# A change to a kernel

A Trainium2 kernel in raw Bass. Each change is traced through the code before it is run; then its result is given, and at the end why.

## The inputs

From the reference program:

~~~python
D_MODEL = 1024
BATCH = 1
SEQ = 256
DEPTH = 1
N_MEM = 256
EPS = 1e-5
NEG = -1e30
BIG = 1e30
N_HEADS_A = 8
N_KV_A = 2
HG_A = N_HEADS_A // N_KV_A
DH_A = 64
CMP_BLOCK = 32
CMP_STRIDE = 16
SUB_PER_CMP = CMP_BLOCK // CMP_STRIDE
SLC_BLOCK = 64
SUB_PER_SLC = SLC_BLOCK // CMP_STRIDE
N_SEL = 16
WINDOW = 512
PHI_HIDDEN = 128
Q_BLOCK = 64
N_HEADS_B = 4
DH_B = 128
CONV_K = 4
CHUNK = 64
NSA_Q = N_HEADS_A * DH_A
NSA_KV = N_KV_A * DH_A
NSA_GATES = 3 * N_HEADS_A
M_INNER = N_HEADS_B * DH_B
IN_COLS = NSA_Q + 6 * NSA_KV + NSA_GATES + 2 * M_INNER + 2 * N_HEADS_B + 2 * D_MODEL
N_HEADS_X = 4
DH_X = D_MODEL // N_HEADS_X
N_EXPERTS = 32
TOP_K = 4
D_FF = D_MODEL
SWIGLU_LIMIT = 7.0
SWIGLU_ALPHA = 1.702
MOE_BLOCK = 256
kernel_name = 'hybrid_nsa_mlstm_moe_block'
~~~

The reference program's inputs, by name, type and shape:

~~~text
x: float32 [1, 256, 1024]
mem: float32 [1, 256, 1024]
g_mix: float32 [1, 1024]
w_in: float32 [1, 1024, 4384]
pe_cmp_k: float32 [1, 32, 64]
pe_cmp_v: float32 [1, 32, 64]
w_phi1_k: float32 [1, 2048, 128]
w_phi2_k: float32 [1, 128, 64]
w_phi1_v: float32 [1, 2048, 128]
w_phi2_v: float32 [1, 128, 64]
w_conv: float32 [1, 4, 512]
b_conv: float32 [1, 512]
w_q_m: float32 [1, 4, 128, 128]
w_k_m: float32 [1, 4, 128, 128]
w_v_m: float32 [1, 4, 128, 128]
b_i: float32 [1, 4]
b_f: float32 [1, 4]
mh_gain: float32 [1, 512]
skip_m: float32 [1, 512]
w_up_a: float32 [1, 512, 1024]
w_up_b: float32 [1, 512, 1024]
w_o_mix: float32 [1, 1024, 1024]
g_x: float32 [1, 1024]
g_mem: float32 [1, 1024]
w_q_x: float32 [1, 1024, 1024]
w_k_x: float32 [1, 1024, 1024]
w_v_x: float32 [1, 1024, 1024]
w_o_x: float32 [1, 1024, 1024]
g_ffn: float32 [1, 1024]
w_router: float32 [1, 1024, 32]
b_router: float32 [1, 32]
w_gu: float32 [1, 32, 1024, 2048]
b_gu: float32 [1, 32, 2048]
w_down: float32 [1, 32, 1024, 1024]
b_down: float32 [1, 32, 1024]
g_final: float32 [1024]
~~~

## The kernel

This version passes the check below. Parts that the changes do not touch are left out, as marked.

~~~python
from contextlib import ExitStack
import concourse.bass as bass
from concourse import mybir
F32 = mybir.dt.float32
I32 = mybir.dt.int32
ALU = mybir.AluOpType
ACT = mybir.ActivationFunctionType
AX = mybir.AxisListType
P = 128
T = 256
TT = T // P
D = 1024
C = D // P
EPS = 1e-5
NEG = -1e30
HA, DA = 8, 64
PAIRS = HA // 2
CMP_BLOCK, CMP_STRIDE = 32, 16
NCMP = T // CMP_STRIDE - 1
CW = 16
HM, DM = 4, 128
HX = 4
NE, TOPK = 32, 4
SLOTS = 64
MORE = T // SLOTS - 1
NBLK = NE + T * TOPK // SLOTS - 1
BCOL = 48
# ... lines 28 to 34 left out
GW = XM0 - KW0
GCOL = GW + 2 * HM
R_MIX, R_X, R_MEM, R_FFN, R_BC, R_WC, R_GAIN, R_SKIP, R_PEK, R_PEV = 0, 8, 16, 24, 32, 36, 52, 56, 64, 96
SLOT_N = 6
# ... lines 39 to 45 stand in the diff
DMAS = {"kwg": 2, "phik": 2, "phiv": 2}
EXPERT_PIECES = ["gu0", "gu1", "gu2", "gu3", "dn0", "dn1"]
HEADS = 5
FILL = [("ga", n) for n in range(4)] + [("gb", n) for n in range(4)] + \
       [("kx", n) for n in range(4)] + [("vx", n) for n in range(4)]
# ... lines 51 to 57 stand in the diff
            g += [f"ta{h - 1}", f"tb{h - 1}"]
        if h < HA:
            g += [f"sc{h}_0", f"sc{h}_1"] + filler_names(h)[:1]
# ... lines 61 to 76 left out
    for h in range(1, HX):
        g += [f"pt{h}", f"ox{h - 1}"]
    g += [f"ox{HX - 1}"]
# ... lines 80 to 86 stand in the diff
        at[name] = (b, uses[b])
        uses[b] += 1
    return at
AT = placed_groups()
YB = 0
GBK, UBK, XBK, ZBK = 4, 5, 6, 7
def program(nc, A, out):
    ctx = ExitStack()
    with ctx:
        def sb(name, shape, dt=F32):
            return ctx.enter_context(nc.sbuf_tensor(name, shape, dt))
        def sem(name):
            return ctx.enter_context(nc.semaphore(name))
        ps = ctx.enter_context(nc.psum_tensor("ps", [P, BANKS, 512], F32))
        ring = sb("ring", [P, SLOT_N, SLOT_W])
        r_x = sb("r_x", [P, TT * D])
        r_odd = [sb(f"r_odd{j}", [P, SLOT_W]) for j in range(4)]
        r_gbx = sb("r_gbx", [P, 1672 + SLOT_W])
        r_odd.append(r_gbx[:, 1672:1672 + SLOT_W])
        r_at, r_mem = r_odd[0][:, 0:TT * D], r_odd[0][:, TT * D:SLOT_W]
        r_tp, r_hT = r_odd[1][:, 0:2 * HM * T], r_odd[1][:, 2 * HM * T:SLOT_W]
# ... lines 108 to 111 left out
        r_gb = r_gbx[:, 0:C * T]
# ... lines 113 to 117 left out
        r_p = r_tp[:, HM * T:2 * HM * T]
        r_dm = sb("r_dm", [P, 2 * 2 * T])
        kskw = r_at[:, 0:4 * T].rearrange("p (b g t) -> p b g t", b=2, g=2)
        vsvw = r_at[:, 4 * T:6 * T].rearrange("p (b t e) -> p b t e", b=2, t=TT)
        kcvc = r_at[:, 6 * T:8 * T].rearrange("p (b t) -> p b t", b=2)
# ... lines 123 to 138 left out
        def small(n):
            small_at[0] += n
            assert small_at[0] <= 512
            return sm[:, small_at[0] - n:small_at[0]]
        ss, msq, std, rstd = small(8), small(8), small(8), small(8)
# ... lines 144 to 157 left out
        hst = small(8)
        brow = small(NE)
        cst2 = small(16)
        lnm = small(8)
# ... lines 162 to 167 stand in the diff
        mem_tok = r_mem.rearrange("p (t d) -> p t d", t=TT)
        vx = mem_tok
        xs = r_xs.rearrange("p (t d) -> p t d", t=TT)
        mqk = r_xs.rearrange("p (h k t) -> p h k t", h=HM, k=2)
        hT = r_hT.rearrange("p (c t) -> p c t", c=C)
# ... lines 173 to 186 left out
        gmix = kcvc[0:C, 0, 0:P]
        so = r_so.rearrange("p (t d) -> p t d", t=TT)
        xm = r_xm.rearrange("p (h t) -> p h t", h=HM)
# ... lines 190 to 192 left out
        hs = r_tmp.rearrange("p (t h e) -> p t h e", t=TT, h=HM)
        blocks = r_dm[:, 0:2 * CMP_BLOCK * NCMP].rearrange("p (k s j) -> p k s j", k=2, s=CMP_BLOCK)
# ... lines 195 to 200 stand in the diff
        junk = {"mix": r_hT, "mem": r_memT, "x": r_xs, "ffn": r_xs}
        lg = r_gb[:, 0:64].rearrange("p (t e) -> p t e", t=TT)
        lgm = r_gb[:, 64:128].rearrange("p (t e) -> p t e", t=TT)
        top = r_gb[:, 128:144].rearrange("p (t e) -> p t e", t=TT)
        mask = r_gb[:, 144:208].rearrange("p (t e) -> p t e", t=TT)
        gexp = r_gb[:, 208:272].rearrange("p (t e) -> p t e", t=TT)
        gate = r_gb[:, 272:336].rearrange("p (t e) -> p t e", t=TT)
        gsum = r_gb[:, 336:340]
# ... lines 209 to 211 left out
        cnt = r_gb[0:NE, 864:865]
# ... lines 213 to 215 left out
        rank = r_gb[0:NE, 928:928 + MORE]
# ... lines 217 to 224 left out
        lge = r_gb[:, 1608:1672].rearrange("p (t e) -> p t e", t=TT)
        pos_b = r_kx[:, 1536:1536 + TT * BCOL].rearrange("p (t b) -> p t b", t=TT)
        gate_b = r_kx[:, 1536 + TT * BCOL:1536 + 2 * TT * BCOL].rearrange("p (t b) -> p t b", t=TT)
# ... lines 228 to 231 left out
        gfin = r_xmc[:, 0:D]
        odd_slot = [r_odd[j].rearrange("p (k n) -> p k n", k=2 if j < 4 else 4) for j in range(HEADS)]
# ... lines 234 to 242 left out
        placeg = r_dm[:, 256:512].rearrange("p (t s) -> p t s", t=TT)
        scat = r_dm[:, 512:768]
        loaded = [sem(f"loaded{i}") for i in range(SLOT_N)]
        freed = [sem(f"freed{i}") for i in range(SLOT_N)]
# ... lines 247 to 253 stand in the diff
        odd_freed = [sem(f"odd_freed{j}") for j in range(HEADS)]
        consts, p_chain = sem("consts"), sem("p_chain")
        v_chain, a_chain = sem("v_chain"), sem("a_chain")
        sq_done, msq_ready = sem("sq_done"), sem("msq_ready")
        std_ready, xs_ready = sem("std_ready"), sem("xs_ready")
        gate_e, blk_ready, gelu_in = sem("gate_e"), sem("blk_ready"), sem("gelu_in")
        gelu_e, gelu_done = sem("gelu_e"), sem("gelu_done")
        fabs_ready, softp_ready = sem("fabs_ready"), sem("softp_ready")
        rows_ready, em_done = sem("rows_ready"), sem("em_done")
        conv_ready, silu_e, xc_ready = sem("conv_ready"), sem("silu_e"), sem("xc_ready")
        cm_in, cm_e, cm_done = sem("cm_in"), sem("cm_e"), sem("cm_done")
        s_max, s_exp = sem("s_max"), sem("s_exp")
        s_fac, s_prob = sem("s_fac"), sem("s_prob")
# ... lines 267 to 273 stand in the diff
        g_limited, sig_done, h_ready = sem("g_limited"), sem("sig_done"), sem("h_ready")
# ... lines 275 to 282 stand in the diff
        for n, name in enumerate(PIECES):
            s = n % SLOT_N
            dmas[s] += DMAS.get(name, 1)
            slot_of[name], need[name] = s, 16 * dmas[s]
        eslot = {name: (len(PIECES) + j) % SLOT_N for j, name in enumerate(EXPERT_PIECES)}
        def bank(name):
            return ps[:, AT[name][0], :]
        def drained_of(eng, name):
            b, turn = AT[name]
            eng.wait_ge(drained[b], turn + 1)
        def filled_of(eng, name):
            b, turn = AT[name]
            eng.wait_ge(filled[b], turn + 1)
        def is_block(i, n):
            return isinstance(i, int) and i == n
        def wslot(name, rows_, width):
            return ring[:, slot_of[name], 0:rows_ * width].rearrange("p (c n) -> p c n", c=rows_)
# ... lines 300 to 302 left out
        gu_dram = A["w_gu"].rearrange("l e (j p k) n -> (l e) j p k n", k=2, p=P)
        dn_dram = A["w_down"].rearrange("l e (j p k) n -> (l e) j p k n", k=4, p=P)
        more = slice(NE, NE + 16)
# ... lines 306 to 315 stand in the diff
                if n >= SLOT_N:
                    filled_of(sp, LAST_USE[PIECES[n - SLOT_N]])
                w8 = wslot(name, C, 512)
# ... lines 319 to 327 left out
                elif name in ("phik", "phiv"):
                    w = wslot(name, CMP_BLOCK, P)
                    src = A["w_phi1_" + name[-1]][0].rearrange("(s d) n -> d s n", d=DA)
# ... lines 331 to 383 left out
            def odd_half(e, j, k):
                sp.dma_start(odd_slot[j][:, k], gu_dram[e, j][:, k]).then_inc(odd_loaded[j], 16)
            def odd_piece(e, j):
                sp.dma_start(odd_slot[j], gu_dram[e, j] if j < 4 else dn_dram[e, j - 4]).then_inc(odd_loaded[j], 16)
            def odd_heads(p):
                for j in range(HEADS):
                    sp.wait_ge(odd_freed[j], p)
                    odd_piece(p * 2 + 1, j)
            def even_heads(p):
                for j in range(HEADS):
                    sp.wait_ge(freed[eslot[EXPERT_PIECES[j]]], p)
                    expert_piece(p * 2, j)
            def others(i):
                for j in range(HEADS, 6):
                    sp.wait_ge(freed[eslot[EXPERT_PIECES[j]]], i)
                    expert_piece(i, j)
# ... lines 400 to 407 left out
            odd_piece(1, 4)
            filled_of(sp, "ox3")
# ... lines 410 to 416 stand in the diff
            even_heads(1)
            others(1)
            for p in (1, 2):
# ... lines 420 to 422 left out
                others(p * 2 + 1)
            with sp.Fori(3, NE // 2 - 1) as p:
                others(p * 2)
# ... lines 426 to 434 stand in the diff
            drained_of(sp, "meta")
            nblk = sp.value_load(cnt_i[0:1, 0:1], min_val=NE, max_val=NBLK)
            with sp.If(nblk > NE):
                with sp.Fori(NE, nblk) as i:
                    e = sp.value_load(cnt_i[0:1, bass.ds(i - (NE - 1), 1)], min_val=0, max_val=NE - 1)
                    for j in range(6):
# ... lines 441 to 449 stand in the diff
            def link(ins):
                count[0] += 1
                ins.then_inc(p_chain, 1)
                pool.wait_ge(p_chain, count[0])
# ... lines 454 to 462 left out
            link(pool.affine_select(out=ident[:], in_=ident[:], compare_op=ALU.not_equal, fill=1.0, base=0,
                                    pattern=[[-1, P]], channel_multiplier=1))
            pool.affine_select(out=causal[:, P:T], in_=causal[:, P:T], compare_op=ALU.is_ge, fill=NEG, base=0,
# ... lines 466 to 471 stand in the diff
                last = pool.affine_select(out=mmaskc[:, t], in_=ones[:, 0:CW], compare_op=ALU.is_ge, fill=0.0,
                                          base=P * t - (CMP_BLOCK - 1), pattern=[[-CMP_STRIDE, CW]],
                                          channel_multiplier=1)
# ... lines 475 to 482 left out
            for q in range(4):
                link(pool.affine_select(out=blksel4[:, 0:NE], in_=blksel4[:, 0:NE], compare_op=ALU.not_equal, fill=1.0,
                                        base=-q * NE, pattern=[[-1, NE]], channel_multiplier=1))
            pool.affine_select(out=strict, in_=ones[:], compare_op=ALU.is_gt, fill=0.0, base=0,
                               pattern=[[1, T]], channel_multiplier=-1).then_inc(consts, 1)
        @block.scalar
        def _(act):
            count = [0]
            def link(ins):
                count[0] += 1
                ins.then_inc(a_chain, 1)
                act.wait_ge(a_chain, count[0])
            def squares(n, name, src, prefix=None):
                for t in range(TT):
                    if prefix:
                        drained_of(act, f"{prefix}0_{t}")
                        drained_of(act, f"{prefix}1_{t}")
                    nc.scalar.activation(junk[name][:, t * D:(t + 1) * D], src[:, t], ACT.Square,
                                         accum_out=ss[:, 2 * n + t:2 * n + t + 1]).then_inc(sq_done, 1)
                act.wait_ge(msq_ready, n + 1)
                nc.scalar.activation(std[:, 2 * n:2 * n + 2], msq[:, 2 * n:2 * n + 2], ACT.Sqrt).then_inc(std_ready, 1)
            def gained(name, dst, g0, n):
                filled_of(act, name)
                b, _ = AT[name]
                for j in range(2):
                    last = nc.scalar.activation(dst[:, 2 * n + j], bank(name)[:, j * T:(j + 1) * T], ACT.Copy,
                                                scale=vT[:, g0 + 2 * n + j:g0 + 2 * n + j + 1])
                last.then_inc(drained[b], 1)
            def copy(name, dst, src, func=ACT.Copy, **kw):
                filled_of(act, name)
# ... lines 513 to 522 stand in the diff
            act.wait_ge(mem_loaded, 32)
            squares(1, "mem", mem_tok)
            copy("q0", qT[:, 0:2], bank("q0").rearrange("p (c t) -> p c t", c=2))
# ... lines 526 to 528 left out
            for half in range(2):
                for g in range(2):
                    nc.scalar.activation(kskw[half * DA:(half + 1) * DA, 1, g], bank("kwvw")[g * DA:(g + 1) * DA, 0:T],
# ... lines 532 to 541 stand in the diff
            act.wait_ge(conv_ready, 1)
            nc.scalar.activation(r_xc, r_tmp, ACT.Tanh, scale=0.5).then_inc(silu_e, 1)
            drained_of(act, "vec")
# ... lines 545 to 548 left out
            nc.scalar.activation(hid2, hid2, ACT.Tanh, scale=0.7978845608028654).then_inc(gelu_e, 1)
# ... lines 550 to 553 left out
            nc.scalar.activation(emcol, cmcol[:, 1], ACT.Exp, scale=-1.0).then_inc(em_done, 1)
# ... lines 555 to 623 left out
            def cross_scale(h):
                act.wait_ge(cx_inv, h + 1)
                for t in range(TT):
                    j = 2 * (h % 2) + t
                    last = nc.scalar.activation(px[h // 2][:, j], px[h // 2][:, j], ACT.Copy,
                                                scale=rinvx[:, 2 * h + t:2 * h + t + 1])
# ... lines 630 to 641 left out
            act.dma_start(wr, A["w_router"][0].rearrange("(c p) e -> p c e", p=P)).then_inc(wr_loaded, 16)
# ... lines 643 to 648 left out
            square_root_table()
            squares(3, "ffn", x_tok, "ro")
            act.wait_ge(r_top, 1)
# ... lines 652 to 680 stand in the diff
            def begin(name):
                b, turn = AT[name]
                if turn:
                    pe.wait_ge(drained[b], turn)
                return ps[:, b, :]
            def end(name, ins):
                ins.then_inc(filled[AT[name][0]], 1)
            def weights(name):
                pe.wait_ge(loaded[slot_of[name]], need[name])
# ... lines 690 to 696 left out
            def feature_group(name, ws, src, kk=C, ready=None):
                o = begin(name)
                for j, w in enumerate(ws):
                    for k in range(kk):
                        if ready and j == 0:
                            ready(k)
                        last = mm(o[:, j * T:(j + 1) * T], w(k), src[:, k, :], start=(k == 0), stop=(k == kk - 1))
                return last
            def token_part(o, w, n, src, t, ready=None):
                for k in range(C):
                    if ready:
                        ready(k)
                    last = mm(o, src[:, k, t * P:(t + 1) * P], w[:, k, 0:n], start=(k == 0), stop=(k == C - 1))
                return last
            def stationary(w, j):
                return lambda k: w[:, k, j * P:(j + 1) * P]
            def chunks_of(prefix):
                return lambda k: drained_of(pe, f"{prefix}{k // 2}")
            pe.wait_ge(consts, 1)
            pe.wait_ge(gmix_loaded, 16)
            end("gmix", nc.tensor.transpose(begin("gmix")[:, 0:C], gmix, ident[0:C, 0:C]))
            pe.wait_ge(xs_ready, 2)
# ... lines 719 to 726 left out
            end("vec", nc.tensor.transpose(begin("vec")[:, 0:P], vrow, ident[:]))
# ... lines 728 to 734 left out
            weights("kwg")
            w = wslot("kwg", C, GCOL)
            feature_group("kwvw", [stationary(w, 0)], hT)
# ... lines 738 to 757 stand in the diff
            oo = [begin("cmpA"), begin("cmpB")]
            wk, wv = wslot("phik", CMP_BLOCK, P), wslot("phiv", CMP_BLOCK, P)
# ... lines 760 to 767 left out
            pe.wait_ge(xs_ready, 4)
# ... lines 769 to 774 left out
            drained_of(pe, "cmpB")
# ... lines 776 to 995 left out
                cross_turn(h)
                cross_values(h - 1)
# ... lines 998 to 1006 stand in the diff
                    b = YB + 2 * t + n
# ... lines 1008 to 1014 stand in the diff
            mm(o[:, NE:2 * NE], strict[:, P:T], mask[:, 0], start=True, stop=False)
            end("slot", mm(o[:, NE:2 * NE], strict[:, 0:P], mask[:, 1], start=False, stop=True))
# ... lines 1017 to 1028 left out
            def scatter():
                for t in range(TT):
                    for n in range(2):
# ... lines 1032 to 1038 stand in the diff
                              skip_group_check=True)
                return last
            def slots_by_expert():
                o = begin("pos")
                mm(o[0:NE, 0:T], mask[:, 0], strict, start=True, stop=False)
                mm(o[0:NE, P:T], mask[:, 1], strict[:, 0:P], start=False, stop=True)
                for t in range(TT):
# ... lines 1046 to 1051 stand in the diff
                        mm(o[q * NE:(q + 1) * NE, t * P:(t + 1) * P], gate[:, t], ident[:], start=True, stop=True)
                for t in range(TT):
                    last = mm(o[0:NE, T:T + 1], mask[:, t], ones[:, 0:1], start=(t == 0), stop=(t == 1))
# ... lines 1055 to 1072 left out
            def down_biases():
                drained_of(pe, "cnt")
                for half in range(2):
                    if half:
                        pe.wait_ge(half_biased, 4)
                    for t in range(TT):
                        for n in range(2):
# ... lines 1080 to 1085 stand in the diff
                    return lambda k, a: odd_slot[j][:, k, a:a + 512]
                s = eslot[EXPERT_PIECES[j]]
                pe.wait_ge(loaded[s], uses * 16 + (16 * dmas[s] + 16))
                w = ring[:, s].rearrange("p (k n) -> p k n", k=2 if j < 4 else 4)
                return lambda k, a: w[:, k, a:a + 512]
            def biases():
                for b in range(2):
                    for n in range(2):
                        q = 2 * b + n
                        mm(ps[n * SLOTS:(n + 1) * SLOTS, GBK + b, :], cur[q * NE:(q + 1) * NE, :],
# ... lines 1096 to 1103 stand in the diff
                    last.then_inc(odd_freed[j] if odd and j < HEADS else freed[eslot[EXPERT_PIECES[j]]], 1)
                    after(j)
            def turn_places():
# ... lines 1107 to 1109 left out
            def turn_hidden():
                for c in range(4):
                    last = nc.tensor.transpose(ps[:, ZBK, c * P:(c + 1) * P], hact_rows[:, c], ident[:])
                last.then_inc(ht_done, 1)
            def down(i, heads_used, odd):
# ... lines 1115 to 1120 stand in the diff
            def tables(j):
                if j == 0:
                    slots_by_expert()
# ... lines 1124 to 1128 left out
                else:
                    down_biases()
# ... lines 1131 to 1137 stand in the diff
                        tables if with_tables else lambda j: None)
                if not is_block(i, 0):
                    pe.wait_ge(yslot_ready, i)
# ... lines 1141 to 1145 left out
                if not (is_block(i, NE - 2) or is_block(i, NE - 1)):
                    pe.wait_ge(place_ready, pair + 2)
                    pe.wait_ge(xg_ready, i + 2)
# ... lines 1149 to 1157 left out
            def late_block(i):
# ... lines 1159 to 1162 left out
                pe.wait_ge(xg_ready, i + 1)
# ... lines 1164 to 1180 left out
            drained_of(pe, "rt")
            drained_of(pe, "slot")
# ... lines 1183 to 1193 left out
            pe.wait_ge(yslot_ready, NE)
            pe.wait_ge(scat_ready, NE)
            scatter()
            nblk = pe.value_load(cnt_i[0:1, 0:1], min_val=NE, max_val=NBLK)
# ... lines 1198 to 1201 left out
        def _(dve):
            count = [0]
            V = nc.vector
            def link(ins):
                count[0] += 1
                ins.then_inc(v_chain, 1)
                dve.wait_ge(v_chain, count[0])
# ... lines 1209 to 1215 stand in the diff
                link(V.reciprocal(rstd[:, 2 * n:2 * n + 2], std[:, 2 * n:2 * n + 2]))
                for t in range(TT if dst is not None else 0):
                    V.tensor_scalar(dst[:, t], src[:, t], rstd[:, 2 * n + t:2 * n + t + 1], None, ALU.mult)\
                        .then_inc(xs_ready, 1)
            def gained(name, dst, g0, n):
                filled_of(dve, name)
                g = vT[:, g0 + 2 * n:g0 + 2 * n + 2].unsqueeze(2).broadcast_to([P, 2, T])
                drain(name, V.tensor_tensor(dst[:, 2 * n:2 * n + 2],
                                            bank(name).rearrange("p (c t) -> p c t", c=2), g, ALU.mult))
# ... lines 1225 to 1233 stand in the diff
            dve.wait_ge(mem_loaded, 32)
            norm(1, mem_tok, mem_tok)
            filled_of(dve, "vec")
            drain("vec", V.tensor_copy(vT[:, C:P], bank("vec")[:, C:P]))
            drained_of(dve, "vec")
# ... lines 1239 to 1241 left out
                    V.tensor_copy(kskw[half * DA:(half + 1) * DA, 0, g], bank("ksvs")[g * DA:(g + 1) * DA, 0:T])
            drain("ksvs", V.tensor_copy(vsvw[:, 0], bank("ksvs")[:, T:2 * T].rearrange("p (t e) -> p t e", t=TT)))
            drained_of(dve, "kcvc")
# ... lines 1245 to 1254 left out
            drain("gn", V.tensor_copy(gflat, bank("gn")[:, 0:2 * 24]))
# ... lines 1256 to 1258 left out
            drain("if", V.tensor_copy(rows[:, 1], bank("if")[32:32 + HM, T:2 * T]))
# ... lines 1260 to 1264 left out
            drain("xm1", V.tensor_copy(xm[:, 2:4], bank("xm1").rearrange("p (c t) -> p c t", c=2)))
# ... lines 1266 to 1473 left out
            def cross_inv(h):
                drained_of(dve, f"sx{h}")
                V.reciprocal(rinvx[:, 2 * h:2 * h + 2], rsumx[:, 2 * h:2 * h + 2]).then_inc(cx_inv, 1)
            def cross_turned(h):
                filled_of(dve, f"pt{h}")
                drain(f"pt{h}", V.tensor_copy(pxT[:, h % 2], bank(f"pt{h}").rearrange("p (m t) -> p m t", m=2)))
# ... lines 1480 to 1488 left out
            for h in range(1, HX):
                if h >= 2:
                    filled_of(dve, f"ox{h - 2}")
# ... lines 1492 to 1497 stand in the diff
                last = V.scalar_tensor_tensor(out=lg[:, t], in0=bank("rt")[:, t * NE:(t + 1) * NE],
                                              scalar=rstd[:, 6 + t:7 + t], in1=brow, op0=ALU.mult, op1=ALU.add)
            drain("rt", last)
            drained_of(dve, "rt")
# ... lines 1502 to 1504 left out
            V.tensor_scalar(negtop.unsqueeze(2), top[:, :, 0:1], -1.0, None, ALU.mult).then_inc(r_top, 1)
# ... lines 1506 to 1513 left out
            link(V.tensor_scalar(gsum[:, 0:2], gsum[:, 0:2], -1.0, float(TOPK), ALU.mult, ALU.add))
            for t in range(TT):
# ... lines 1516 to 1530 stand in the diff
                                        scalar=1024.0, in1=mask, op0=ALU.add, op1=ALU.mult))
            drain("slot", V.tensor_scalar(own, own, -1024.0, None, ALU.add))
            drained_of(dve, "slot")
            def pick_expert(i):
                V.tensor_copy(cur, blksel4[:, bass.ds(i, 1)].broadcast_to([P, SLOTS])).then_inc(cur_ready, 1)
# ... lines 1536 to 1542 left out
            def take_half(n, bank_, buf, q):
                dve.wait_ge(gathered, n + 1)
                V.tensor_tensor(xg[:, buf, 4 * q:4 * q + 4], ps[:, bank_, :].rearrange("p (c s) -> p c s", c=4),
                                gain_half[q], ALU.mult).then_inc(xg_ready, 1)
            def take_late(i):
                dve.wait_ge(gathered, i + 1)
                V.tensor_tensor(xg[:, 0, :, 0:SLOTS], ps[:, XBK, :].rearrange("p (c s) -> p c s", c=C), gain_ffn,
                                ALU.mult).then_inc(xg_ready, 1)
            def further_blocks():
                filled_of(dve, "pos")
                link(V.tensor_copy(mT, bank("pos")[0:NE, T:2 * T]))
                link(V.scalar_tensor_tensor(out=posT, in0=bank("pos")[0:NE, 0:T], scalar=1024.0, in1=mT, op0=ALU.add,
                                            op1=ALU.mult))
                drain("pos", V.tensor_scalar(posT, posT, -1024.0, None, ALU.add))
                filled_of(dve, "cnt")
                V.tensor_copy(gateT4, bank("cnt")[:, 0:T])
                drain("cnt", V.tensor_copy(cnt, bank("cnt")[0:NE, T:T + 1]))
                drained_of(dve, "cnt")
# ... lines 1561 to 1567 left out
                drain("rank", V.tensor_copy(rank, bank("rank")[0:NE, 0:MORE]))
# ... lines 1569 to 1582 left out
                link(V.tensor_copy(metas[:, 1:17], bank("meta")[0:1, 0:16]))
                link(V.tensor_reduce(metas[:, 0:1], bank("meta")[0:1, 16:16 + MORE], AX.X, ALU.add))
                link(V.tensor_scalar(metas[:, 0:1], metas[:, 0:1], float(NE), None, ALU.add))
                drain("meta", V.tensor_copy(cnt_i[:, 0:17], metas[:, 0:17]))
                filled_of(dve, "blk")
                V.tensor_copy(pos_b[:, :, more], bank("blk")[:, 0:32].rearrange("p (t b) -> p t b", t=TT))
                drain("blk", V.tensor_copy(gate_b[:, :, more], bank("blk")[:, 32:64].rearrange("p (t b) -> p t b", t=TT)))
# ... lines 1590 to 1605 left out
            def hidden_turned(i):
                dve.wait_ge(ht_done, i + 1)
                V.tensor_copy(hactT.rearrange("p c n s -> p (c n s)"), ps[:, ZBK, :]).then_inc(hT_ready, 1)
            def block_steps(i, pair, buf, odd, with_tables=False):
                if not is_block(i, 0):
                    dve.wait_ge(scat_ready, i)
                places_with_gates(i)
                if not odd and not is_block(i, NE - 2):
                    find_slots(i + 2, 2)
                if with_tables:
                    further_blocks()
                hidden(i, pair, odd)
                if not is_block(i, NE - 1):
                    pick_expert(i + 1)
                if not (is_block(i, NE - 2) or is_block(i, NE - 1)):
                    take_half(i + 2, XBK, 1 - buf, odd)
                hidden_turned(i)
# ... lines 1623 to 1630 left out
            def four_blocks(n, tables_in=None):
                for e in range(4):
# ... lines 1633 to 1638 stand in the diff
            four_blocks(0)
            with dve.Fori(1, 6) as n:
# ... lines 1641 to 1661 stand in the diff
        "w_gu", "b_gu", "w_down", "b_down", "g_final"]
def kernel(**inputs):
# ... lines 1664 to 1677 left out
~~~

## The check

Each version is built for the chip and then run in the instruction-level simulator with its race detector on. The run must end, and the outputs must be finite and agree with the reference within bounds. A version can fail by a data race, a semaphore race, a deadlock, NaN or inf, wrong values, a read of memory that it has not written, or a refusal by the build. The simulator fills memory that was never written with NaN and refuses most reads of bytes that still belong to an earlier tile.

## Change 1, to the kernel above

~~~diff
--- before.py
+++ after.py
@@ -39,7 +39,7 @@
 SLOT_W = 4096
 PIECES = ["q", "kcvs", "kwg", "xm", "phik", "phiv", "op", "ga0", "ga1", "gb0", "gb1",
           "kx0", "kx1", "vx0", "vx1", "ua", "ub", "om0", "om1", "qx0", "qx1", "ox0", "ox1"]
-LAST_USE = {"q": "q1", "kcvs": "ksvs", "kwg": "if", "xm": "xm1", "phik": "cmpB", "phiv": "cmpB", "op": "op1",
+LAST_USE = {"q": "q1", "kcvs": "ksvs", "kwg": "nw", "xm": "xm1", "phik": "cmpB", "phiv": "cmpB", "op": "op1",
             "ga0": "ga1", "ga1": "ga3", "gb0": "gb1", "gb1": "gb3", "kx0": "kx1", "kx1": "kx3", "vx0": "vx1",
             "vx1": "vx3", "ua": "ub3", "ub": "ub3", "om0": "om0_1", "om1": "om1_1", "qx0": "qx1", "qx1": "qx3",
             "ox0": "ro0_1", "ox1": "ro1_1"}
@@ -51,7 +51,7 @@
 def filler_names(step):
     return [f"{k}{n}" for k, n in FILL[2 * step:2 * step + 2]]
 def group_order():
-    g = ["gmix", "tm0", "tm1", "tm2", "tm3", "q0", "q1", "vec", "kcvc", "ksvs", "kwvw", "gn", "if", "xm0", "xm1",
+    g = ["gmix", "tm0", "tm1", "tm2", "tm3", "q0", "q1", "vec", "kcvc", "ksvs", "kwvw", "nw", "xm0", "gn", "if", "xm1",
          "cmpA", "cmpB", "te0", "te1", "te2", "te3", "op0", "cmpT", "op1", "cmp2", "csA", "csB", "mt"]
     for h in range(HA + 1):
         if h >= 1:
@@ -80,7 +80,7 @@
     g += ["ro0_0", "ro0_1", "ro1_0", "tf0", "tf1", "ro1_1", "tf2", "tf3"]
     return g
 BANKS = 8
-ROUTING = [("rt", 4), ("slot", 5), ("pos", 7), ("cnt", 6), ("rank", 7), ("meta", 6), ("blk", 7)]
+ROUTING = [("rw", 4), ("rt", 5), ("slot", 4), ("pos", 7), ("cnt", 6), ("rank", 7), ("meta", 6), ("blk", 7)]
 def placed_groups():
     at, uses = {}, [0] * BANKS
     for name, b in [(name, i % BANKS) for i, name in enumerate(group_order())] + ROUTING:
@@ -162,6 +162,8 @@
         warm = small(1)
         nmaxx, rsumx, rinvx, rs16 = small(8), small(8), small(8), small(2)
         iota_p = small(2)
+        eps_col = small(1)
+        stack4 = small(32)
         gain2 = small(C)
         x_tok = r_x[:].rearrange("p (t d) -> p t d", t=TT)
         pT = r_x[:].rearrange("p (b k n) -> p b k n", b=2, k=2)
@@ -195,6 +197,8 @@
         dm = r_dm[:].rearrange("p (b s t) -> p b s t", b=2, s=2)
         px = [r_p.rearrange("p (t m) -> p t m", t=4), r_tmp.rearrange("p (t m) -> p t m", t=4)]
         wr = r_kx[:, 1536:1536 + C * NE].rearrange("p (c e) -> p c e", c=C)
+        nar4 = r_p[:, 512:768]
+        rw4 = r_gb[:, 1680:1936]
         hid_rows, hidT, hid2 = r_p[:, 0:P], r_p[:, P:2 * P], r_p[:, 2 * P:3 * P]
         gelT = r_p[:, 3 * P:4 * P].rearrange("p (g k j) -> p g k j", g=2, k=2)
         pxT = r_dm[:].rearrange("p (b m t) -> p b m t", b=2, m=2)
@@ -247,7 +251,8 @@
         filled = [sem(f"filled{i}") for i in range(BANKS)]
         drained = [sem(f"drained{i}") for i in range(BANKS)]
         vrow_clear, vec_loaded, gmix_loaded = sem("vrow_clear"), sem("vec_loaded"), sem("gmix_loaded")
-        x_loaded, mem_loaded = sem("x_loaded"), sem("mem_loaded")
+        x_loaded, mem_loaded = [sem(f"x_loaded{t}") for t in range(TT)], sem("mem_loaded")
+        first_sq, first_scaled = sem("first_sq"), sem("first_scaled")
         small_loaded, wm_loaded, x_again, wr_loaded = sem("small_loaded"), sem("wm_loaded"), sem("x_again"), sem("wr_loaded")
         late_loaded, gfin_loaded = sem("late_loaded"), sem("gfin_loaded")
         odd_loaded = [sem(f"odd_loaded{j}") for j in range(HEADS)]
@@ -267,7 +272,7 @@
         dm_e, var_ready, lstd_ready = sem("dm_e"), sem("var_ready"), sem("lstd_ready")
         hn_ready, merged_ready = sem("hn_ready"), sem("merged_ready")
         cx_max, cx_inv, cx_prob = sem("cx_max"), sem("cx_inv"), sem("cx_prob")
-        r_top, r_exp, r_gate = sem("r_top"), sem("r_exp"), sem("r_gate")
+        r_top, r_exp, r_gate, r_mask = sem("r_top"), sem("r_exp"), sem("r_gate"), sem("r_mask")
         r_ovf, r_sel = sem("r_ovf"), sem("r_sel")
         place_ready, placeg_ready = sem("place_ready"), sem("placeg_ready")
         gathered, xg_ready = sem("gathered"), sem("xg_ready")
@@ -275,8 +280,9 @@
         cur_ready, ht_done, hT_ready, g_chain = sem("cur_ready"), sem("ht_done"), sem("hT_ready"), sem("g_chain")
         pt_done, scat_ready = sem("pt_done"), sem("scat_ready")
         half_biased = sem("half_biased")
-        yslot_ready, scattered = sem("yslot_ready"), sem("scattered")
-        fin_sq, fin_v, fin_std = sem("fin_sq"), sem("fin_v"), sem("fin_std")
+        yslot_ready, scattered = sem("yslot_ready"), [sem(f"scattered{t}") for t in range(TT)]
+        rest_loaded = [sem(f"rest_loaded{j}") for j in range(3)]
+        eps_ready, fin_std, fin_rstd = sem("eps_ready"), sem("fin_std"), sem("fin_rstd")
         out_ready, out_sem = sem("out_ready"), sem("out_sem")
         slot_of, need = {}, {}
         dmas = [0] * SLOT_N
@@ -306,10 +312,8 @@
         block = ctx.enter_context(nc.Block())
         @block.sync
         def _(sp):
-            sp.dma_start(gmix, A["g_mix"][0].rearrange("(c p) -> c p", p=P)).then_inc(gmix_loaded, 16)
             x_dram = A["x"][0].rearrange("(t p) d -> p t d", p=P)
-            for t in range(TT):
-                sp.dma_start(x_tok[:, t], x_dram[:, t]).then_inc(x_loaded, 16)
+            sp.dma_start(x_tok[:, 0], x_dram[:, 0]).then_inc(x_loaded[0], 16)
             def piece(name):
                 s = slot_of[name]
                 n = PIECES.index(name)
@@ -410,7 +414,7 @@
             odd_half(1, 0, 1)
             odd_half(1, 1, 0)
             first_block(range(4, 6))
-            sp.wait_ge(sq_done, 8)
+            sp.wait_ge(sq_done, 7)
             odd_half(1, 2, 1)
             filled_of(sp, "rt")
             odd_half(1, 1, 1)
@@ -426,9 +430,19 @@
                 odd_heads(p)
                 others(p * 2 + 1)
                 even_heads(p + 1)
+            def in_halves(dst, src, n, whole, rest):
+                sp.dma_start(dst[:, 0:n // 2], src[:, 0:n // 2]).then_inc(whole, 16)
+                sp.dma_start(dst[:, n // 2:n], src[:, n // 2:n]).then_inc(rest, 16)
             others(NE - 2)
-            odd_heads(NE // 2 - 1)
-            others(NE - 1)
+            for j in range(HEADS):
+                sp.wait_ge(odd_freed[j], NE // 2 - 1)
+                if j < 3:
+                    odd_piece(NE - 1, j)
+            in_halves(odd_slot[3], gu_dram[NE - 1, 3], 2, odd_loaded[3], rest_loaded[0])
+            in_halves(odd_slot[4], dn_dram[NE - 1, 0], 4, odd_loaded[4], rest_loaded[1])
+            s = eslot["dn1"]
+            sp.wait_ge(freed[s], NE - 1)
+            in_halves(ring[:, s].rearrange("p (k n) -> p k n", k=4), dn_dram[NE - 1, 1], 4, loaded[s], rest_loaded[2])
             sp.wait_ge(odd_freed[2], NE // 2)
             sp.dma_start(gfin, A["g_final"].rearrange("(a d) -> a d", a=1).partition_broadcast(P))\
                 .then_inc(gfin_loaded, 16)
@@ -441,9 +455,11 @@
                         sp.wait_ge(freed[eslot[EXPERT_PIECES[j]]], i - NE // 2 if j < HEADS else i)
                         expert_piece(e, j)
             for t in range(TT):
-                sp.wait_ge(out_ready, t + 1)
-                sp.dma_start(out[0, t * P:(t + 1) * P], x_tok[:, t]).then_inc(out_sem, 16)
-            sp.wait_ge(out_sem, 16 * TT)
+                for n in range(2):
+                    part = slice(n * 512, (n + 1) * 512)
+                    sp.wait_ge(out_ready, 2 * t + n + 1)
+                    sp.dma_start(out[0, t * P:(t + 1) * P, part], x_tok[:, t, part]).then_inc(out_sem, 16)
+            sp.wait_ge(out_sem, 16 * 2 * TT)
         @block.gpsimd
         def _(pool):
             count = [0]
@@ -466,6 +482,9 @@
                                pattern=[[-1, P]], channel_multiplier=1)
             pool.affine_select(out=upper, in_=ones[:, 0:P], compare_op=ALU.is_ge, fill=0.0, base=0,
                                pattern=[[1, P]], channel_multiplier=-1)
+            for q in range(4):
+                link(pool.affine_select(out=stack4, in_=stack4, compare_op=ALU.not_equal, fill=1.0, base=-32 * q,
+                                        pattern=[[-1, 32]], channel_multiplier=1))
             for t in range(TT):
                 pool.affine_select(out=rmaskc[:, t], in_=rmaskc[:, t], compare_op=ALU.is_ge, fill=NEG,
                                    base=P * t - (CMP_BLOCK - 1), pattern=[[-CMP_STRIDE, CW]], channel_multiplier=1)
@@ -513,10 +532,16 @@
                 nc.scalar.activation(dst, src, func, **kw).then_inc(drained[AT[name][0]], 1)
             def square_root_table():
                 nc.scalar.activation(warm, warm, ACT.Sqrt)
+            act.dma_start(gmix, A["g_mix"][0].rearrange("(c p) -> c p", p=P)).then_inc(gmix_loaded, 16)
+            act.dma_start(x_tok[:, 1], A["x"][0].rearrange("(t p) d -> p t d", p=P)[:, 1]).then_inc(x_loaded[1], 16)
             act.wait_ge(consts, 1)
             square_root_table()
-            act.wait_ge(x_loaded, 32)
-            squares(0, "mix", x_tok)
+            act.wait_ge(x_loaded[0], 16)
+            nc.scalar.activation(junk["mix"][:, 0:D], x_tok[:, 0], ACT.Square, accum_out=ss[:, 0:1]).then_inc(sq_done, 1)
+            act.wait_ge(msq_ready, 1)
+            nc.scalar.activation(std[:, 0:2], msq[:, 0:2], ACT.Sqrt).then_inc(std_ready, 1)
+            act.wait_ge(first_scaled, 1)
+            nc.scalar.activation(xs[:, 0], x_tok[:, 0], ACT.Copy, scale=rstd[:, 0:1]).then_inc(xs_ready, 1)
             drained_of(act, "gmix")
             gained("tm0", hT, R_MIX, 0)
             gained("tm2", hT, R_MIX, 2)
@@ -532,10 +557,11 @@
                                          ACT.Copy)
             nc.scalar.activation(vsvw[:, 1], bank("kwvw")[:, T:2 * T].rearrange("p (t e) -> p t e", t=TT), ACT.Copy)\
                 .then_inc(drained[AT["kwvw"][0]], 1)
+            copy("nw", nar4, bank("nw")[:, 0:T])
+            copy("xm0", xm[:, 0:2], bank("xm0").rearrange("p (c t) -> p c t", c=2))
             drained_of(act, "gn")
             nc.scalar.activation(gates[:].rearrange("p t h b -> p (t h b)"),
                                  gates[:].rearrange("p t h b -> p (t h b)"), ACT.Tanh, scale=0.5).then_inc(gate_e, 1)
-            copy("xm0", xm[:, 0:2], bank("xm0").rearrange("p (c t) -> p c t", c=2))
             act.wait_ge(fabs_ready, 1)
             link(nc.scalar.activation(rows[:, 3], rows[:, 2], ACT.Exp, scale=-1.0))
             nc.scalar.activation(rows[:, 3], rows[:, 3], ACT.Ln, bias=1.0).then_inc(softp_ready, 1)
@@ -652,29 +678,33 @@
             for t in range(TT):
                 last = nc.scalar.activation(gexp[:, t], lg[:, t], ACT.Exp, bias=negtop[:, t:t + 1])
             last.then_inc(r_exp, 1)
-            def block_steps(i):
+            def block_steps(i, last=False):
                 act.wait_ge(g_limited, i + 1)
                 nc.scalar.activation(sig, gact, ACT.Sigmoid, scale=1.702).then_inc(sig_done, 1)
                 act.wait_ge(pt_done, i + 1)
                 nc.scalar.activation(scat, ps[:, GBK, 0:T], ACT.Copy).then_inc(scat_ready, 1)
+                if last:
+                    square_root_table()
                 act.wait_ge(freed[eslot["dn1"]], i + 1)
                 nc.scalar.activation(y_slot, ps[:, ZBK, :], ACT.Copy).then_inc(yslot_ready, 1)
             block_steps(0)
-            with act.Fori(1, NE) as i:
+            with act.Fori(1, NE - 1) as i:
                 block_steps(i)
+            block_steps(NE - 1, True)
             drained_of(act, "meta")
             nblk = act.value_load(cnt_i[0:1, 0:1], min_val=NE, max_val=NBLK)
             with act.If(nblk > NE):
                 with act.Fori(NE, nblk) as i:
                     block_steps(i)
-            square_root_table()
-            act.wait_ge(scattered, nblk)
+                square_root_table()
+            act.wait_ge(eps_ready, 1)
             for t in range(TT):
-                nc.scalar.activation(r_hT[:, t * D:(t + 1) * D],
-                                     ps[:, YB + 2 * t:YB + 2 * t + 2, :].rearrange("p b n -> p (b n)"), ACT.Square,
-                                     accum_out=ss[:, t:t + 1]).then_inc(fin_sq, 1)
-            act.wait_ge(fin_v, 1)
-            nc.scalar.activation(std[:, 0:2], msq[:, 0:2], ACT.Sqrt).then_inc(fin_std, 1)
+                act.wait_ge(scattered[t], nblk)
+                link(nc.scalar.activation(r_hT[:, t * D:(t + 1) * D],
+                                          ps[:, YB + 2 * t:YB + 2 * t + 2, :].rearrange("p b n -> p (b n)"), ACT.Square,
+                                          accum_out=ss[:, t:t + 1]))
+                nc.scalar.activation(std[:, t:t + 1], ss[:, t:t + 1], ACT.Sqrt, scale=1.0 / D,
+                                     bias=eps_col).then_inc(fin_std, 1)
         @block.tensor
         def _(pe):
             mm = nc.tensor.matmul
@@ -738,20 +768,30 @@
             for t in range(TT):
                 last = token_part(bank("kwvw")[:, T + t * P:T + t * P + P], w[:, :, P:2 * P], P, hT, t)
             end("kwvw", last)
+            def narrow(name, cols_, src, ready=None):
+                o = begin(name)
+                for k in range(C):
+                    if ready:
+                        ready(k)
+                    j = 32 * (k % 4)
+                    last = mm(o[j:j + 32, 0:T], cols_(k), src[:, k, :], start=(k < 4), stop=(k >= 4),
+                              skip_group_check=True)
+                end(name, last)
+            narrow("nw", lambda k: w[:, k, 2 * P:2 * P + 32], hT)
+            weights("xm")
+            w = wslot("xm", C, 512)
+            end("xm0", feature_group("xm0", [stationary(w, 0), stationary(w, 1)], hT))
+            drained_of(pe, "nw")
             o = begin("gn")
             for t in range(TT):
-                last = token_part(o[:, t * 24:(t + 1) * 24], w[:, :, 2 * P:2 * P + 24], 24, hT, t)
+                last = mm(o[:, t * 24:(t + 1) * 24], nar4[:, t * P:(t + 1) * P], stack4[:, 0:24], start=True, stop=True)
             end("gn", last)
             o = begin("if")
-            for k in range(C):
-                for j in range(2):
-                    last = mm(o[32 * j:32 * j + HM, j * T:(j + 1) * T], w[:, k, GW + HM * j:GW + HM * j + HM], hT[:, k, :],
-                              start=(k == 0), stop=(k == C - 1))
+            for j in range(2):
+                last = mm(o[32 * j:32 * j + HM, j * T:(j + 1) * T], stack4[:, 24 + HM * j:24 + HM * j + HM], nar4,
+                          start=True, stop=True)
             end("if", last)
-            weights("xm")
-            w = wslot("xm", C, 512)
-            for n in range(2):
-                end(f"xm{n}", feature_group(f"xm{n}", [stationary(w, 2 * n), stationary(w, 2 * n + 1)], hT))
+            end("xm1", feature_group("xm1", [stationary(w, 2), stationary(w, 3)], hT))
             weights("phik")
             weights("phiv")
             pe.wait_ge(blk_ready, 2)
@@ -998,9 +1038,11 @@
             cross_values(HX - 1)
             project_and_turn("ro", "ox", oxT, "tf", chunks_of("ox"))
             pe.wait_ge(wr_loaded, 16)
+            narrow("rw", lambda k: wr[:, k, :], hT, chunks_of("tf"))
+            drained_of(pe, "rw")
             o = begin("rt")
             for t in range(TT):
-                last = token_part(o[:, t * NE:(t + 1) * NE], wr, NE, hT, t, chunks_of("tf"))
+                last = mm(o[:, t * NE:(t + 1) * NE], rw4[:, t * P:(t + 1) * P], stack4, start=True, stop=True)
             end("rt", last)
             for t in range(TT):
                 for n in range(2):
@@ -1008,7 +1050,7 @@
                     drained_of(pe, [name for name in AT if AT[name][0] == b][-1])
                     mm(ps[:, b, :], ident[:], x_tok[:, t, n * 512:(n + 1) * 512], start=True, stop=False,
                        skip_group_check=True)
-            pe.wait_ge(r_gate, 1)
+            pe.wait_ge(r_mask, 1)
             pe.wait_ge(consts, 2)
             o = begin("slot")
             mm(o[:, 0:NE], strict[:, 0:P], mask[:, 0], start=True, stop=True)
@@ -1032,7 +1074,7 @@
                         half = slice(n * SLOTS, (n + 1) * SLOTS)
                         last = mm(ps[:, YB + 2 * t + n, :], scat[half, t * P:(t + 1) * P], y_slot[half, :],
                                   start=False, stop=False, skip_group_check=True)
-                last.then_inc(scattered, 1)
+                    last.then_inc(scattered[t], 1)
             def halves(bk, stationary_, moving, start, stop):
                 for n in range(2):
                     last = mm(ps[n * SLOTS:(n + 1) * SLOTS, bk, :], stationary_, moving(n), start=start, stop=stop,
@@ -1046,6 +1088,7 @@
                     last = mm(o[0:NE, T + t * P:T + t * P + P], mask[:, t], ident[:], start=True, stop=True)
                 end("pos", last)
             def gates_and_counts():
+                pe.wait_ge(r_gate, 1)
                 o = begin("cnt")
                 for t in range(TT):
                     for q in range(4):
@@ -1080,6 +1123,9 @@
                             strip = slice((2 * n + half) * NE, (2 * n + half + 1) * NE)
                             mm(ps[:, YB + 2 * t + n, half * T:(half + 1) * T], gateT4[strip, t * P:(t + 1) * P],
                                bdn_rows[strip, :], start=False, stop=False, skip_group_check=True).then_inc(half_biased, 1)
+            def second_half(j, i):
+                if is_block(i, NE - 1) and j >= 3:
+                    pe.wait_ge(rest_loaded[j - 3], 16)
             def piece_rows(j, uses, odd):
                 if odd and j < HEADS:
                     pe.wait_ge(odd_loaded[j], uses * 16 + (32 if j < 3 else 16))
@@ -1096,8 +1142,12 @@
                            bgu_rows[q * NE:(q + 1) * NE, :], start=True, stop=False, skip_group_check=True)
             def gate_up(xs_, i, heads_used, odd, after):
                 for j in range(4):
+                    if is_block(i, 0) and j % 2 == 0:
+                        pe.wait_ge(xg_ready, 1 + j // 2)
                     w = piece_rows(j, heads_used if j < HEADS else i, odd)
                     for k in range(2):
+                        if k == 1:
+                            second_half(j, i)
                         kk = 2 * j + k
                         for b in range(2):
                             last = halves(GBK + b, xs_(kk), lambda n: w(k, b * D + n * 512), False, kk == 7)
@@ -1115,6 +1165,8 @@
                 for j in range(2):
                     w = piece_rows(4 + j, heads_used if 4 + j < HEADS else i, odd)
                     for k in range(4):
+                        if k == 2:
+                            second_half(4 + j, i)
                         last = halves(ZBK, hactT[:, k, j], lambda n: w(k, n * 512), j == 0 and k == 0,
                                       j == 1 and k == 3)
                     last.then_inc(odd_freed[4 + j] if odd and 4 + j < HEADS else freed[eslot[EXPERT_PIECES[4 + j]]], 1)
@@ -1131,7 +1183,8 @@
                     drained_of(pe, "blk")
                     drained_of(pe, "meta")
             def expert_block(i, pair, buf, odd, with_tables=False):
-                pe.wait_ge(xg_ready, pair * 2 + 2)
+                if not is_block(i, 0):
+                    pe.wait_ge(xg_ready, pair * 2 + 2)
                 if with_tables:
                     pe.wait_ge(yslot_ready, i)
                 gate_up(lambda kk: xg[:, buf, kk, odd * SLOTS:(odd + 1) * SLOTS], i, pair, odd,
@@ -1209,7 +1262,7 @@
             def drain(name, ins):
                 ins.then_inc(drained[AT[name][0]], 1)
             def norm(n, src, dst):
-                dve.wait_ge(sq_done, 2 * n + 2)
+                dve.wait_ge(sq_done, 2 * n + 1)
                 V.tensor_scalar(msq[:, 2 * n:2 * n + 2], ss[:, 2 * n:2 * n + 2], 1.0 / D, EPS, ALU.mult, ALU.add)\
                     .then_inc(msq_ready, 1)
                 dve.wait_ge(std_ready, n + 1)
@@ -1225,9 +1278,18 @@
             def col(r):
                 return vT[:, r:r + 1]
             dve.wait_ge(consts, 1)
+            dve.wait_ge(x_loaded[1], 16)
+            V.scalar_tensor_tensor(out=junk["mix"][:, D:2 * D], in0=x_tok[:, 1], scalar=1.0, in1=x_tok[:, 1],
+                                   op0=ALU.mult, op1=ALU.mult, accum_out=ss[:, 1:2]).then_inc(first_sq, 1)
             filled_of(dve, "gmix")
             drain("gmix", V.tensor_copy(vT[:, 0:C], bank("gmix")[:, 0:C]))
-            norm(0, x_tok, xs)
+            dve.wait_ge(sq_done, 1)
+            dve.wait_ge(first_sq, 1)
+            V.tensor_scalar(msq[:, 0:2], ss[:, 0:2], 1.0 / D, EPS, ALU.mult, ALU.add).then_inc(msq_ready, 1)
+            dve.wait_ge(std_ready, 1)
+            V.reciprocal(rstd[:, 0:2], std[:, 0:2]).then_inc(first_scaled, 1)
+            dve.wait_ge(first_scaled, 1)
+            V.tensor_scalar(xs[:, 1], x_tok[:, 1], rstd[:, 1:2], None, ALU.mult).then_inc(xs_ready, 1)
             drained_of(dve, "gmix")
             gained("tm1", hT, R_MIX, 1)
             gained("tm3", hT, R_MIX, 3)
@@ -1492,6 +1554,8 @@
                 cross_turned(h)
             residual_and_turned("ro", 1.0, "tf", R_FFN)
             norm(3, None, None)
+            filled_of(dve, "rw")
+            drain("rw", V.tensor_copy(rw4, bank("rw")[:, 0:T]))
             dve.wait_ge(consts, 2)
             filled_of(dve, "rt")
             for t in range(TT):
@@ -1516,15 +1580,8 @@
                 last = V.scalar_tensor_tensor(out=lge[:, t], in0=lgm[:, t], scalar=gsum[:, t:t + 1], in1=lge[:, t],
                                               op0=ALU.is_le, op1=ALU.mult)
             link(last)
-            link(V.tensor_tensor(mask, gate, lge, ALU.add))
-            dve.wait_ge(r_exp, 1)
-            link(V.tensor_tensor(gexp, gexp, mask, ALU.mult))
-            link(V.tensor_reduce(gsum[:, 0:2], gexp, AX.X, ALU.add))
-            link(V.reciprocal(gsum[:, 2:4], gsum[:, 0:2]))
-            V.tensor_tensor(gate, gexp, gsum[:, 2:4].unsqueeze(2).broadcast_to([P, TT, NE]), ALU.mult)\
-                .then_inc(r_gate, 1)
-            dve.wait_ge(r_gate, 1)
-            V.tensor_copy(gate_b[:, :, 0:NE], gate)
+            V.tensor_tensor(mask, gate, lge, ALU.add).then_inc(r_mask, 1)
+            dve.wait_ge(r_mask, 1)
             filled_of(dve, "slot")
             own = pos_b[:, :, 0:NE]
             link(V.scalar_tensor_tensor(out=own, in0=bank("slot")[:, 0:2 * NE].rearrange("p (t e) -> p t e", t=TT),
@@ -1633,6 +1690,14 @@
                     block_steps(n * 4 + e, n * 2 + e // 2, e // 2, e % 2, e == tables_in)
             find_slots(0, 2)
             pick_expert(0)
+            dve.wait_ge(r_exp, 1)
+            link(V.tensor_tensor(gexp, gexp, mask, ALU.mult))
+            link(V.tensor_reduce(gsum[:, 0:2], gexp, AX.X, ALU.add))
+            link(V.reciprocal(gsum[:, 2:4], gsum[:, 0:2]))
+            V.tensor_tensor(gate, gexp, gsum[:, 2:4].unsqueeze(2).broadcast_to([P, TT, NE]), ALU.mult)\
+                .then_inc(r_gate, 1)
+            dve.wait_ge(r_gate, 1)
+            link(V.tensor_copy(gate_b[:, :, 0:NE], gate))
             dve.wait_ge(late_loaded, 16 * 9)
             take_half(0, XBK, 0, 0)
             take_half(1, ZBK, 0, 1)
@@ -1641,21 +1706,21 @@
                 four_blocks(n)
             four_blocks(6, 0)
             four_blocks(7)
+            V.memset(eps_col, EPS).then_inc(eps_ready, 1)
             dve.wait_ge(scat_ready, NE)
             nblk = dve.value_load(cnt_i[0:1, 0:1], min_val=NE, max_val=NBLK)
             with dve.If(nblk > NE):
                 with dve.Fori(NE, nblk) as i:
                     late_steps(i)
-            dve.wait_ge(fin_sq, 2)
             dve.wait_ge(gfin_loaded, 16)
-            V.tensor_scalar(msq[:, 0:2], ss[:, 0:2], 1.0 / D, EPS, ALU.mult, ALU.add).then_inc(fin_v, 1)
-            dve.wait_ge(fin_std, 1)
-            V.reciprocal(rstd[:, 0:2], std[:, 0:2]).then_inc(fin_v, 1)
-            dve.wait_ge(fin_v, 2)
             for t in range(TT):
-                V.scalar_tensor_tensor(out=x_tok[:, t], in0=ps[:, YB + 2 * t:YB + 2 * t + 2, :]
-                                       .rearrange("p b n -> p (b n)"), scalar=rstd[:, t:t + 1], in1=gfin,
-                                       op0=ALU.mult, op1=ALU.mult).then_inc(out_ready, 1)
+                dve.wait_ge(fin_std, t + 1)
+                V.reciprocal(rstd[:, t:t + 1], std[:, t:t + 1]).then_inc(fin_rstd, 1)
+                dve.wait_ge(fin_rstd, t + 1)
+                for n in range(2):
+                    part = slice(n * 512, (n + 1) * 512)
+                    V.scalar_tensor_tensor(out=x_tok[:, t, part], in0=ps[:, YB + 2 * t + n, :], scalar=rstd[:, t:t + 1],
+                                           in1=gfin[:, part], op0=ALU.mult, op1=ALU.mult).then_inc(out_ready, 1)
 _INS = ["x", "mem", "g_mix", "w_in", "pe_cmp_k", "pe_cmp_v", "w_phi1_k", "w_phi2_k", "w_phi1_v", "w_phi2_v",
         "w_conv", "b_conv", "w_q_m", "w_k_m", "w_v_m", "b_i", "b_f", "mh_gain", "skip_m", "w_up_a", "w_up_b",
         "w_o_mix", "g_x", "g_mem", "w_q_x", "w_k_x", "w_v_x", "w_o_x", "g_ffn", "w_router", "b_router",
~~~

### Trace

1. Hunks, in order.
- LAST_USE: "kwg" is released by "nw". The group order gains "nw" and moves "xm0" ahead of "gn".
- ROUTING: "rw" takes bank 4, "rt" moves to 5, "slot" stays at 4.
- New smalls: eps_col (1 column), stack4 (32).
- New views: nar4 = r_p[:, 512:768], rw4 = r_gb[:, 1680:1936].
- Semaphores: x_loaded and scattered become lists. New ones are first_sq, first_scaled, r_mask, rest_loaded, eps_ready and fin_rstd.
- SP: gmix and x tile 1 leave this queue, the sq_done wait becomes 7, three of the last expert's pieces are split in halves, the output goes in four parts.
- Pool: four selects build stack4.
- ACT: two DMAs, split first norm, "nw" copy, last block peeled, new tail.
- PE: narrow() for the small projections, r_mask instead of r_gate before "slot", r_gate wait in gates_and_counts, second_half waits, earlier start of block 0, scattered per t.
- DVE: split first norm, "rw" drain into rw4, gate work moved later, new tail.

2. First norm. ACT squares tile 0 into r_hT[:, 0:1024] (sq_done 1). DVE squares tile 1 into 1024:2048 (first_sq 1). DVE waits on both before msq, ACT takes the root, and DVE's reciprocal raises first_scaled to 1. ACT writes xs[:, 0] and DVE xs[:, 1], so xs_ready reaches 2, which is what PE awaits. Could ACT's "tm2" gain overwrite DVE's square junk unordered? No: ACT has passed `act.wait_ge(first_scaled, 1)`, which follows first_sq.

3. sq_done afterwards: squares(1) gives 3, the next 5, n=3 gives 7. `dve.wait_ge(sq_done, 2 * n + 1)` asks 3, 5, 7, and SP asks 7. The counts agree.

4. narrow("nw"). XM0 - KW0 spans 256 + 24 columns, so GW = 280 and GCOL = 288, and `w[:, k, 2 * P:2 * P + 32]` ends exactly at 288. k = 0..3 start strips 0, 32, 64, 96; k = 4..7 add to the same strips. Does a later start clear an earlier partial sum? The Trainium skill's PSUM page states that the first-matmul flag clears bits by bank and 32-partition quadrant, and each strip is its own quadrant. All four starts are harmless to each other.

5. stack4. With base -32q the selects place 1.0 at [32q + m, m], so a product with stack4 adds the four strips. This needs zeros in stack4 first. The clearing lines are left out; `warm` is read by a Sqrt with no printed write either, which suggests the small area is cleared as a whole, but that stays unseen. PE reads it after consts >= 1, whose increment is also unprinted.

6. nar4. r_p is 1024 columns (HM*T). hid_rows, hidT, hid2 and gelT fill 0:512, nar4 takes 512:768. ACT writes it before `drained_of(pe, "nw")`. No printed overlap in time.

7. Banks. Sixteen groups now precede cmpA: nw 3, xm0 4, gn 5, if 6, xm1 7, cmpA 0. ACT drains nw, then xm0, then waits for gn; DVE drains gn, which PE issues after xm0 and the nw drain. No cycle. Later groups shift by one bank; begin() computes its turn from AT, and the residual matmuls find the last name by bank, so those follow the shift. Code between groups that is left out cannot be checked.

8. rw4. What backs columns 1680:1936 of r_gb? `r_gb = r_gbx[:, 0:C * T]` is columns 0:2048 of r_gbx. `r_odd.append(r_gbx[:, 1672:1672 + SLOT_W])` makes r_odd[4] columns 1672:5768 of the same tensor, and odd_slot[4] views r_odd[4]. rw4 therefore lies wholly inside odd_slot[4], at its columns 8:264. The other routing scratch stops at 1672 (`lge = r_gb[:, 1608:1672]`).

9. Is odd_slot[4] in use by then? SP runs `odd_piece(1, 4)` before `filled_of(sp, "ox3")`: expert 1's first down piece goes into all 4096 columns, on odd_loaded[4]. ox3 is filled before the "ro" and "tf" groups, and "rw" is filled after tf. SP's issue needs nothing from the router, so the DMA is issued ahead of, or beside, the cross-attention tail.

10. Who writes rw4? DVE: `filled_of(dve, "rw")` then `V.tensor_copy(rw4, bank("rw")[:, 0:T])`. Printed waits before it are on sq_done, std_ready and filled; none is on odd_loaded[4]. Could an earlier PE wait order the DMA transitively? The printed wait on odd_loaded[4] is in piece_rows for odd blocks, first in block 1, long after. The Trainium skill's DMA page says landing is known only from the completion semaphore, so issue from SP orders nothing. The DMA's write and DVE's write of the same SBUF bytes are unordered, as are the DMA's write and PE's reads `rw4[:, t * P:(t + 1) * P]`.

11. Could the piece be reloaded after rw4? Block 1 waits odd_loaded[4] >= 0*16 + 16, which this one DMA meets; the next load of that slot is behind odd_freed. So even where the DMA lands first, 256 columns of expert 1's w_down rows are replaced by router partial sums, and PE multiplies by them.

12. Gates. "slot" waits r_mask only. find_slots(0, 2) precedes the gate work, while gate_b is filled before block_steps(0), and "cnt" waits r_gate. DVE raises r_gate without needing "pos". No cycle.

13. Last expert. rest_loaded[0..2] receive 16 each; second_half covers j = 3 at k = 1, j = 4 and 5 at k = 2. Those match the halves of a 2-row and two 4-row pieces.

14. Tail. eps_col is set before eps_ready. scattered[t] gains 1 per n if the deeper indentation holds, so 2 per block, against `act.wait_ge(scattered[t], nblk)`. The diff moves `last.then_inc` from the level of the outer t body to...its old indent was one level under `def scatter` loops.

15. Correction to 14: `for n` sits at 20 spaces, its body at 24, and the new line at 20, which is the t loop's body. One increment per t and block, so nblk is right.

16. Ranking. The clash of step 10 is met at the router, before any output exists, and rests on printed lines: an unordered DMA write against a DVE write and PE reads. If the detector ordered them through something unseen, wrong expert 1 weights would remain. The forecast is a data race on r_gbx columns 1680:1936, with wrong values as the second possibility.

Verdict before the run: it fails with a data race (chance of passing: 4 in 100).

### Result

The version failed with a data race.

~~~text
RaceCondition: Single-core race (core 0)
WRITE(r_gbx) without proper synchronization with prior op WRITE(r_gbx) that updates odd_loaded4 to 16, but this WRITE only waited on odd_loaded4 >= 0. The prior op is SDMA packets on HWDGE queue of SP (qSPDynamicHW) engines 0,1,2,3,4,5,6,7,8,9,10,11,12,13,14,15 (#55 on engine 0).
Prior Instruction I-133 :  SP DMACopy wait:S[filled5]>=16 out=[dt.float32@r_gbx_set+1672:[[5768, 128], [1, 4096]]] in=[dt.float32@in_w_down_dram_set+1048576:[[4096, 128], [1, 4096]]] queue=qSPDynamicHW mode=Copy oob_is_err=True cce_op=AluOpType.bypass single_packet=False ant_dge_precooked=True  update:S[odd_loaded4]+=16
Current Instruction I-4496 : DVE TensorCopy wait:S[filled4]>=19 out=[dt.float32@r_gbx_set+1680:[[5768, 128], [1, 256]]] in=[dt.float32@ps_set+2048:[[4096, 128], [1, 256]]]  update:S[drained4]++1
~~~

## Trying a fix

Steps 8 to 10 found it: `rw4` at `r_gb[:, 1680:1936]` lies inside `odd_slot[4]`. I-133 is SP's DMA into `r_gbx` 1672:5768 (`odd_loaded4` to 16), and I-4496 is DVE's drain of "rw" into 1680:1936, waiting on `filled4` only. A repair needs 256 columns that no load fills before "rt": `r_hT`, dead once "rw" is filled, qualifies.

~~~diff
--- before.py
+++ after.py
@@ -199,5 +199,5 @@
         wr = r_kx[:, 1536:1536 + C * NE].rearrange("p (c e) -> p c e", c=C)
         nar4 = r_p[:, 512:768]
-        rw4 = r_gb[:, 1680:1936]
+        rw4 = r_hT[:, 0:256]
         hid_rows, hidT, hid2 = r_p[:, 0:P], r_p[:, P:2 * P], r_p[:, 2 * P:3 * P]
         gelT = r_p[:, 3 * P:4 * P].rearrange("p (g k j) -> p g k j", g=2, k=2)
~~~

The drain follows `filled_of(dve, "rw")`, hence every read of `hT` by `narrow("rw")`. The next load there, `odd_half(1, 1, 1)`, follows SP's wait for "rt", hence PE's reads of `rw4`. No space or count changes. An unprinted late reader of `hT` seems unlikely. The main risk is a second fault in the moved gate work, the split last expert or the new tail, none reached before this message; their printed counts agree. Chance of passing: 87 in 100.

The patched version passed the check.

The pass confirms that moving `rw4` off the loaded slot removes the race; the patched version was not run on a chip. It cures the fault with the early issue of `odd_piece(1, 4)` kept and no order added. That `hT` has no later reader rests partly on left-out lines, as the forecast grants. Holding `odd_piece(1, 4)` back until "rt" is filled would also serve, at the cost of its early start. The change's other hunks passed only together.

## Why change 1 failed

The deciding rule is the Trainium skill's DMA page: data is known to have landed only at the full completion count. The overlap itself comes from the code. Before the change the router had no `rw4`, and `lge` ended just where the slot begins.

A chip could be harmed in either order. If the DMA lands first, part of the expert's down weights is replaced by router partial sums. If it lands later, `rw4` may be overwritten before the tensor engine reads it; only a landing after those reads would do no harm. Not run.

The trace in hindsight. The forecast of a data race was right. Steps 8 to 10 decided it, with the right columns and the right pair; step 11's consequence follows from the code, not from a run.

False: step 1, ""slot" stays at 4": the old ROUTING has ("slot", 5), so "slot" moves from bank 5 to bank 4; the finding on `rw4` is not touched. Step 10, "Printed waits before it are on sq_done, std_ready and filled": the vector engine's printed waits there also include consts, x_loaded[1], first_sq, first_scaled, mem_loaded and drained; none on odd_loaded[4] stands. Step 14, "from the level of the outer t body": the old increment stood beside the t loop, once per scatter. Its "2 per block" was put right in step 15: one per t and block. Step 12, ""slot" waits r_mask only": the printed `pe.wait_ge(consts, 2)` also stands before it; the finding of no cycle is not touched.

Steps 4 (GW = 280), 5 (zeroed stack4, the first consts increment) and 7 (groups between) rested partly on left-out lines. The patched version's pass bears these out for the simulator.

To carry over. When a change places a new scratch view in a tensor that other names slice too, resolve each view to columns of the base tensor and look for every access to them, by a DMA or an engine, that no wait orders against the new ones. Having the base view wide enough, as with `r_gb` here, does not make the columns free.
